# A change to a kernel

A Trainium2 kernel in Tile. Each change is traced through the code before it is run; then its result is given, and at the end why.

## The inputs

From the reference program:

~~~python
D_MODEL = 1024
BATCH = 1
SEQ = 512
DEPTH = 2
WIDTH_A = D_MODEL // 2
HEAD_DIM_A = 64
N_HEADS_A = WIDTH_A // HEAD_DIM_A
DILATED_BRANCHES = ((128, 1), (512, 4), (2048, 16))
ROPE_THETA = 10000.0
WIDTH_R = D_MODEL // 4
N_HEADS_R = 4
V_DIM_R = WIDTH_R // N_HEADS_R
QK_DIM_R = V_DIM_R // 2
RET_CHUNK = 128
WIDTH_G = D_MODEL // 4
N_HEADS_G = 4
V_DIM_G = WIDTH_G // N_HEADS_G
QK_DIM_G = V_DIM_G // 2
GLA_LOW_RANK = 16
GLA_TAU = 16.0
GLA_CHUNK = 64
MIX_WIDTH = WIDTH_A + WIDTH_R + WIDTH_G
PROJ_SIZES = (WIDTH_A, WIDTH_A, WIDTH_A,
              N_HEADS_R * QK_DIM_R, N_HEADS_R * QK_DIM_R, WIDTH_R, WIDTH_R,
              N_HEADS_G * QK_DIM_G, N_HEADS_G * QK_DIM_G, WIDTH_G, WIDTH_G, GLA_LOW_RANK)
PROJ_WIDTH = sum(PROJ_SIZES)
D_FF = 128 * ((8 * D_MODEL // 3 + 127) // 128)
CONV_WIDTH = 3
DEEPNORM_ALPHA = (2 * DEPTH) ** 0.25
DEEPNORM_BETA = (8 * DEPTH) ** -0.25
LN_EPS = 1e-5
HEAD_NORM_EPS = 1e-6
A_WIDTH = 512
A_CONV = 3
B_WIDTH = 512
def setup_inputs(seed=0):
    out = dict(first_inputs(seed))
    for name, value in second_inputs(seed + 1).items():
        if name != "x":
            out[name + "_2"] = value
    return out
def setup_inputs(seed=0):
    import zlib
    import numpy as np
    out = dict(_drawn_inputs(seed))
    spreads = {}
    factors = {'b_alpha': 5.006,
     'mix_scale': 3.635,
     'conv_b': 4.278,
     'ab_conv_b_bias_2': 5.798,
     'ab_ln_g_2': 2.968,
     'ab_ln_b_2': 7.905,
     'diff_lam_2': 2.88,
     'diff_norm_g_2': 3.28,
     'moe_br_g_2': 37.185,
     'moe_br_e_2': 21.751}
    for name, (base, spread) in spreads.items():
        noise = np.random.default_rng([zlib.crc32(name.encode()), seed]).standard_normal(out[name].shape)
        drawn = base * np.exp(spread * noise) if base else spread * noise
        out[name] = jnp.asarray(drawn.astype(out[name].dtype))
    for name, factor in factors.items():
        out[name] = (out[name] * factor).astype(out[name].dtype)
    return out
~~~

## The kernel

This version passes the check below. Parts that the changes do not touch are left out, as marked.

~~~python
import math
from contextlib import ExitStack, nullcontext
from itertools import chain, islice
import numpy as np
import concourse.bacc as _bacc
import concourse.bass as bass
import concourse.tile as tile
from concourse import mybir
from concourse.bass_utils import run_bass_kernel_spmd
F32 = mybir.dt.float32
F32R = mybir.dt.float32r
I32 = mybir.dt.int32
I16 = mybir.dt.int16
U16 = mybir.dt.uint16
BF16 = mybir.dt.bfloat16
U32 = mybir.dt.uint32
AF = mybir.ActivationFunctionType
OP = mybir.AluOpType
AX = mybir.AxisListType
PSUM = bass.MemoryType.PSUM
DRAM = bass.MemoryType.DRAM
T = 512
D = 1024
NT = 4
KD = 8
DFF = 2816
# ... lines 27 to 38 stand in the diff
RND = 12582912.0
NPT = 24
NPP = 3
NP0 = 20
NPD = 5
NPB = 2
def constants():
    f = np.float32
    c = {}
    c["c_ident"] = np.eye(128, dtype=f)
    p = np.arange(128)
    j = np.arange(512)
    sw = np.zeros((128, 128), f)
    sw[p, (p // 32) * 32 + (p % 32 + 16) % 32] = 1.0
    c["c_swap"] = sw
    a, b = p[:, None], p[None, :]
    same = (a // 64) == (b // 64)
    c["c_bt"] = np.stack([((a <= b) & same) / 16.0, ((a > b) & same) / 16.0], 1).astype(f)
    c["c_blk"] = (same / 64.0).astype(f)
    c["c_gmask"] = ((a <= b) & same).astype(np.uint32)
    c["c_bdmask"] = ((p[:, None] // 32) == (np.arange(256)[None, :] // 64)).astype(f)
    d = p[:, None] - (j[None, :] - 384)
    cnt = (d >= 0) * ((d <= 128).astype(np.int64) + (d % 4 == 0) + (d % 16 == 0))
    with np.errstate(divide="ignore"):
        c["c_lnc"] = np.where(cnt > 0, 8.0 * np.log(np.maximum(cnt, 1).astype(np.float64)), NEG).astype(f)
    lg = np.log(1.0 - 2.0 ** (-5.0 - np.arange(4.0)))
    e = j[None, :] - p[:, None]
    dec = np.where(e[None] >= 0, np.exp(lg[:, None, None] * np.maximum(e, 0)[None]), 0.0) * 32 ** -0.5
    c["c_decay"] = np.ascontiguousarray(dec.transpose(1, 0, 2)).astype(f)
    c["c_tri"] = np.stack([(a < b), np.ones_like(a < b)], 1).astype(f)
    c["c_iota"] = np.tile(np.arange(128, dtype=f)[None], (128, 1))
    q = np.arange(64)
    e = q % 32
    pre, left = e < PRE, q >= 32
    key = np.where(pre, -100.0 + 10 * e, e / 64)
    col = np.zeros((128, 24), f)
    col[:64, 0] = -1000.0 * left
    col[:64, 1] = key
    col[:64, 2] = np.where(pre, 0.0, 2.0)
    col[:64, 3] = e
    for jj in range(2):
# ... lines 80 to 86 stand in the diff
    row[:32, 64:96] = 64.0 * np.eye(32)
    row[:, 96:] = 64.0 * np.arange(NB)
    c["c_row"] = row
    c["c_isscale"] = ((np.arange(48) // 8) % 3 == 1).astype(f).reshape(48, 1)
    c["c_desc"] = np.tile(np.concatenate([4.0 - np.arange(4), (32.0 - np.arange(32)) / 64]).astype(f)[None], (128, 1))
    n = np.arange(0, 2048)
    lr = np.log(np.maximum(n, 1).astype(f) / f(16)) / f(math.log(8.0))
    bk = np.where(n < 16, n, np.minimum(16 + (lr * f(16)).astype(np.int32), 31))
    thr = np.array([0] + [int(np.argmax(bk >= b)) for b in range(1, 32)])
    c["c_thr"] = thr[p % 32].astype(f).reshape(128, 1)
    u = np.arange(640)
    dist = 511 - u
    bk = np.where(dist < 16, dist, 15 + (dist[:, None] >= thr[None, 16:]).sum(1))
    c["c_wind"] = np.concatenate([(bk[None] == np.arange(32)[:, None]) & (dist >= 0), np.where(dist >= 0, 0.0, NEG)[None]]).astype(f)
    c["c_cneg"] = np.where(a >= b, 0.0, NEG).astype(f)
    c["c_step"] = np.arange(T, dtype=f)[None]
    c["c_eq4"] = ((p[:, None] // 32) == np.arange(4)[None, :]).astype(f)
    inv = (1.0 / (f(10000.0) ** (np.arange(0, 64, 2, dtype=f) / f(64)))).astype(f)
    ang = (np.arange(T, dtype=f)[:, None] * inv[None, :]).astype(f)
    cr, sr = np.cos(ang).T, np.sin(ang).T
    c["c_ropea"] = np.stack([np.tile(cr, (4, 1)), np.tile(np.concatenate([-sr, sr]), (2, 1))], 1).astype(f)
    inv = (1.0 / (f(10000.0) ** (np.arange(0, 32, 2, dtype=f) / f(32)))).astype(f)
    ang = (np.arange(T, dtype=f)[:, None] * inv[None, :]).astype(f)
    cr = np.concatenate([np.cos(ang).T, np.cos(ang).T])
    sr = np.concatenate([-np.sin(ang).T, np.sin(ang).T])
    c["c_roper"] = np.stack([np.tile(cr, (4, 1)), np.tile(sr, (4, 1))], 1).astype(f)
    return c
def run(gen):
# ... lines 115 to 127 left out
def bcast(ap_row, n):
    return bass.AP(tensor=ap_row.tensor, offset=ap_row.offset, ap=[[0, 128], [1, n]])
# ... lines 130 to 150 left out
class Halves:
# ... lines 152 to 155 left out
    def split(self, engs):
        self.w = [self.K.split(raw[:, :, s * 128:s * 128 + 128], [8, 128], engs[s]) for raw in self.raw for s in range(2)]
    def load(self):
        self.w = []
        for ap in self.cols:
            raw = self.K.load(ap, [8, 256])
            self.w += [self.K.split(raw[:, :, s * 128:s * 128 + 128], [8, 128]) for s in range(2)]
# ... lines 163 to 176 left out
class HybridStart:
# ... lines 178 to 182 left out
    def load(self):
        K = self.K
        self.w = []
        for hf in range(2):
# ... lines 187 to 190 left out
            for q in range(2):
                h, lo = K.split_buf([2, 400])
                K.hilo(h[:, :, :384], lo[:, :, :384], raw[:, q * 2:q * 2 + 2])
                K.hilo(h[:, :, 384:], lo[:, :, 384:], wag[:, q * 2:q * 2 + 2])
                self.w.append((h, lo))
    def tile(self, t):
# ... lines 197 to 200 left out
        for k in range(KD):
            h, lo = self.w[k // 2]
            K.mm3(acc[:, :400], K.xh[:, k, ts], K.xl[:, k, ts], h[:, k % 2], lo[:, k % 2], k == 0, k == KD - 1)
# ... lines 204 to 208 left out
class ModStart:
    lag = 0
    def __init__(self, K, l, hv):
        self.K, self.l, self.hv = K, l, hv
        self.load, self.first, self.fetch, self.split = hv.load, hv.first, hv.fetch, hv.split
    def begin(self, ab, eng=None):
        self.ab = ab
        for i, p in enumerate((1, 0)):
            (eng or self.K.nc.gpsimd).dma_start(ab[:, i], bcast(self.K.mod[self.l][p], D))
# ... lines 218 to 222 left out
class OutProj:
    def __init__(self, K, w, order, scale=None, after=None):
        self.K, self.order, self.scale, self.after = K, order, scale, after
        self.wo = w.rearrange("(k p) n -> p k n", p=128)
        self.ws, self.acc, self.raws, self.ready, self.begun, self.tag = {}, {}, {}, {}, True, None
    def fetch(self, i):
        self.raws[i] = self.K.load(self.wo[:, self.order[i]:self.order[i] + 2], [2, D])
# ... lines 230 to 239 left out
    def weights(self, i):
# ... lines 241 to 243 left out
        for s in range(2):
            self.ws[self.order[i] + s] = self.K.split(raw[:, s], [D])
# ... lines 246 to 261 left out
    def products(self, t, ks, hfs, start, stop):
# ... lines 263 to 267 left out
        for k in ks:
            h, lo = self.ws[k]
            for hf in hfs:
                cs = slice(hf * 512, hf * 512 + 512)
                K.mm3(self.acc[t, hf], K.xh[:, k, ts], K.xl[:, k, ts], h[:, cs], lo[:, cs], start and k == ks[0], stop and k == ks[-1])
# ... lines 273 to 295 left out
class Final:
# ... lines 297 to 299 left out
    def begin(self, ab, eng=None):
        self.g = ab[:, 0:1]
        (eng or self.K.nc.gpsimd).dma_start(self.g[:, 0], bcast(self.K.I["final_norm_g_2"], D))
# ... lines 303 to 305 left out
    def split(self, engs):
        pass
# ... lines 308 to 312 left out
class Kern:
    def __init__(self, ctx, tc, ins, outs, upto=None):
# ... lines 315 to 318 left out
        self.psum = ctx.enter_context(tc.tile_pool(name="psum", bufs=4, space=PSUM))
# ... lines 320 to 327 left out
        self.x = b.tile([128, NT, D], F32, name="x")
# ... lines 329 to 338 left out
        self.dram = ctx.enter_context(tc.tile_pool(name="dram", bufs=1, space=DRAM))
        self.mod = [self.dram.tile([6, D], F32, name="mod%d" % i) for i in range(2)]
# ... lines 341 to 378 left out
    def split(self, src, shape, eng=None):
        h, l = self.split_buf(shape)
        self.hilo(h, l, src, eng)
        return h, l
# ... lines 383 to 399 left out
    def fm_half(self, ps, w, hf):
        ts = slice(hf * 256, hf * 256 + 256)
        for k in range(KD):
            self.mm3(ps[:, ts], w[0][:, k], w[1][:, k], self.xh[:, k, ts], self.xl[:, k, ts], k == 0, k == KD - 1, skip_group_check=True)
# ... lines 404 to 448 left out
    def hybrid(self, l, start):
# ... lines 450 to 453 left out
        else:
            xd = self.dram.tile([T, D], F32, name="xspill%d" % l)
            xsrc = xd.rearrange("(t p) d -> p t d", p=128)
            sc.dma_start(xsrc, self.x)
        with ExitStack() as es:
            pa = es.enter_context(tc.tile_pool(name="attn", bufs=1, reuse_waits="tile"))
# ... lines 460 to 477 left out
            def centered(t, dst, src):
# ... lines 479 to 481 left out
                v.tensor_reduce(m, src, axis=AX.X, op=OP.add)
# ... lines 483 to 487 left out
            def tm_proj(c0, n, dst):
                kper = 2048 // n
                acc = [self.mm("acc") for _ in range(NT)]
                for k0 in range(0, KD, kper):
                    raw = self.load(w_in[:, k0:k0 + kper, c0:c0 + n], [kper, n])
                    for s in range(2):
                        kh = kper // 2
                        h, lo = self.split(raw[:, s * kh:(s + 1) * kh], [kh, n])
                        for t in range(NT):
                            ts = slice(t * 128, (t + 1) * 128)
                            for k in range(kh):
                                kk = k0 + s * kh + k
                                self.mm3(acc[t][:, :n], self.xh[:, kk, ts], self.xl[:, kk, ts], h[:, k], lo[:, k], kk == 0, kk == KD - 1)
# ... lines 501 to 508 left out
            def gla_decays():
# ... lines 510 to 515 left out
                for t in range(NT):
                    ts = slice(t * 128, (t + 1) * 128)
                    nc.tensor.matmul(ps[:, ts], agT[:, ts], wal, start=(t == 0), stop=True, skip_group_check=True)
# ... lines 519 to 526 left out
                for t in range(NT):
                    ts = slice(t * 128, (t + 1) * 128)
                    nc.tensor.matmul(ps[:, ts], la[:, ts], c["c_bt"][:, 0], start=(t == 0), stop=True, skip_group_check=True)
# ... lines 530 to 532 left out
                for t in range(NT):
                    ts = slice(t * 128, (t + 1) * 128)
                    nc.tensor.matmul(ps[:, ts], c["c_bt"][:, 1], la[:, ts], start=(t == 0), stop=True, skip_group_check=True)
# ... lines 536 to 541 left out
            def blocks(c0, n, emit):
                late = None
                for cc in range(0, n, 256):
                    raw = self.load(w_in[:, :, c0 + cc:c0 + cc + 256], [8, 256])
                    for s in range(2):
                        r = emit((cc // 128) + s, self.fm(self.split(raw[:, :, s * 128:(s + 1) * 128], [8, 128])))
# ... lines 548 to 602 left out
            def g_steps():
                sb = [self.mm() for _ in range(4)]
                for t in range(NT):
                    ts = slice(t * 128, (t + 1) * 128)
                    for h in range(4):
                        hs = slice(32 * h, 32 * h + 32)
                        nc.tensor.matmul(sb[h][:, ts], kt[hs, ts], qt[hs, ts], start=(t == 0), stop=True, skip_group_check=True,
# ... lines 610 to 623 left out
                for j in range(2):
                    ps = self.mm("acc")
                    for t in range(NT):
                        ts = slice(t * 128, (t + 1) * 128)
                        for hh in range(2):
                            h = 2 * j + hh
                            nc.tensor.matmul(ps[64 * hh:64 * hh + 64, ts], kv[:, t, 128 + 64 * h:192 + 64 * h], att[:, h, ts],
                                             start=(t == 0), stop=False, skip_group_check=True)
                    for n in range(1, 8):
                        ns = slice(64 * n, 64 * n + 64)
                        nc.tensor.matmul(ps[:, ns], kvm[:, n - 1, 128 * j:128 * j + 128], qt[:, ns], start=False, stop=(n == 7), skip_group_check=True)
# ... lines 635 to 638 left out
            def r_steps():
                acc = [self.mm("acc") for _ in range(2)]
                for k in range(NT):
                    n = 512 - 128 * k
                    sb = [self.mm() for _ in range(4)]
                    for h in range(4):
                        hs = slice(32 * h, 32 * h + 32)
                        nc.tensor.matmul(sb[h][:, :n], kr[hs, k * 128:k * 128 + 128], qr[hs, k * 128:], start=True, stop=True,
# ... lines 647 to 653 left out
                    for h in range(4):
                        hh = h % 2
                        nc.tensor.matmul(acc[h // 2][64 * hh:64 * hh + 64, k * 128:], vr[:, k, 64 * h:64 * h + 64], ps[h][:, :n],
                                         start=(k == 0), stop=(k == NT - 1), skip_group_check=True)
# ... lines 658 to 686 left out
            def pair_pv(j, i, ps, po):
# ... lines 688 to 696 left out
                for k in range(i + 1):
                    for a in range(2):
                        h = 2 * j + a
                        nc.tensor.matmul(po[64 * a:64 * a + 64, qs], va[:, k, 64 * h:64 * h + 64], ps[a][:, k * 128:k * 128 + 128],
                                         start=(i == 0 and k == 0), stop=(i == NT - 1 and k == i), skip_group_check=True)
# ... lines 702 to 749 left out
    def ffn(self, l, nxt):
        nc, tc, I = self.nc, self.tc, self.I
        v, sc, gp = nc.vector, nc.scalar, nc.gpsimd
        with ExitStack() as es:
            pf = es.enter_context(tc.tile_pool(name="ffn", bufs=1, reuse_waits="tile"))
            wk = es.enter_context(tc.tile_pool(name="fwork", bufs=2, reuse_waits="tile"))
            ext = pf.tile([128, 4, 2, 1024], F32R, name="fsplit")
            ext = [(ext[:, i, 0], ext[:, i, 1]) for i in range(4)]
            self.sps = self.sps0 + ext
            ub = pf.tile([128, 6, 512], F32, name="ub")
            self.junk = None
            self.hbufs = [ub[:, 2 * i:2 * i + 2].rearrange("p a b -> p (a b)") for i in range(3)]
            gb = pf.tile([128, 2, D], F32, name="gb")
            gp.dma_start(gb[:, 0], bcast(I["ln1_g"][l], D))
            gp.dma_start(gb[:, 1], bcast(I["ln1_b"][l], D))
            r0 = pf.tile([88, 2, 128], F32, name="cwr")
# ... lines 766 to 785 left out
            gp.dma_start(gb[:, 0], bcast(I["ln2_g"][l], D))
            gp.dma_start(gb[:, 1], bcast(I["ln2_b"][l], D))
            cw = pf.tile([128, 4, 44], F32, name="cw")
# ... lines 789 to 801 left out
            adar = pf.tile([48, 128], F32, name="adar")
            gp.dma_start(adar, I["ada_b_2"][l].rearrange("(a p) -> a p", p=128))
            ng = pf.tile([48, 128], F32, name="ng")
# ... lines 805 to 807 left out
            isc = self.const("c_isscale", [48, 1], F32, pf)
            adac = pf.tile([128, 48], F32, name="adac")
            late = []
            def ada(cb):
# ... lines 812 to 820 left out
                def cols():
                    ps = self.mm()
                    for a in range(4):
                        nc.tensor.matmul(ps[:, a:a + 1], acc[:, a * 128:a * 128 + 128], self.ones, start=(a == 0), stop=True, skip_group_check=True)
# ... lines 825 to 843 left out
            def down_weights(grp):
                ws, nk = [], len(grp)
                for hf in range(2):
                    raw = self.load(wd[:, grp[0]:grp[0] + nk, hf * 512:hf * 512 + 512], [nk, 512])
                    for s in range(nk // 2):
                        ws.append(self.split(raw[:, 2 * s:2 * s + 2], [2, 512]))
# ... lines 850 to 869 left out
            nxt.begin(pf.tile([128, 2, D], F32, name="nab") if l else None)
            early = None if l else self.attn_early(pf)
            todo = None
            for gi, grp in enumerate(groups):
# ... lines 874 to 883 left out
                for j0 in grp[::2] if gi else ():
                    rg, rv = (self.load(a, [8, 256]) for a in columns(j0))
                    for s in range(2):
                        end = j0 + s == grp[-1]
                        cs = slice(s * 128, s * 128 + 128)
                        ug = conv(self.fm(self.split(rg[:, :, cs], [8, 128])), j0 + s, 0)
# ... lines 890 to 897 left out
                        w = self.split(rv[:, :, cs], [8, 128])
# ... lines 899 to 922 left out
    def modulated_steps(self, t, ab):
# ... lines 924 to 933 left out
        nc.vector.tensor_scalar(mv[:, 1:2], mv[:, 0:1], 1.0 / D, 1e-6, op0=OP.mult, op1=OP.add)
# ... lines 935 to 958 left out
    def second(self):
        pool = self.ctx.enter_context(self.tc.tile_pool(name="second", bufs=1))
        self.g = pool.tile([128, D], F32, name="mg")
    def conv_mixers(self, start):
        nc, tc, I = self.nc, self.tc, self.I
        v, sc, gp = nc.vector, nc.scalar, nc.gpsimd
        gp.dma_start(self.g, bcast(self.mod[0][2], D))
        with ExitStack() as es:
            pa = es.enter_context(tc.tile_pool(name="cm", bufs=1, reuse_waits="tile"))
# ... lines 968 to 1019 left out
            def ahead():
# ... lines 1021 to 1024 left out
                if n < 2 * len(chunks):
                    ws.append(self.split(raws[n // 2][:, :, n % 2 * 128:n % 2 * 128 + 128], [8, 128]))
# ... lines 1027 to 1084 left out
    def moe(self, l, op, nxt):
        nc, tc, I = self.nc, self.tc, self.I
        ds, sure = bass.ds, SURE[l]
        v, sc = nc.vector, nc.scalar
        hrow = self.dram.tile([T, D], F32, name="hrow%d" % l)
        xrow = self.dram.tile([T, D], F32, name="xrow%d" % l)
        with ExitStack() as es:
            pa = es.enter_context(tc.tile_pool(name="moe", bufs=1, reuse_waits="tile"))
            gp = nc.gpsimd
            g = self.g
            if op is not None:
                op.prepare()
            xhf, xlf = (z.rearrange("p k t -> p (k t)") for z in (self.xh, self.xl))
            xg = [z[:, 3 * D:].bitcast(F32) for z in (xlf, xhf)]
            keep = pa.tile([128, 4 * NB + 1], F32, name="keep")
            ci, gs, ei, eu = keep[:, :NB].bitcast(I32), keep[:, NB:2 * NB], keep[:1, 2 * NB:3 * NB + 1].bitcast(I32), keep[:1, 3 * NB + 1:].bitcast(I32)
            ys = [pa.tile([128, D], F32, name="y%d" % i) for i in range(2)]
            sg = pa.tile([128, 512], F32, name="sg")
            aT = [pa.tile([128, 2, 4, 128], F32R, name="aT%d" % i) for i in range(2)]
            ext = [pa.tile([128, 2048], F32, name="mring%d" % i) for i in range(NRING)]
            bufs = [b for e in (*ext[:-4], *self.bufs, ext[-1], ext[-3], ext[-4], self.x[:, :2].rearrange("p t d -> p (t d)"),
                                self.x[:, 2:].rearrange("p t d -> p (t d)"), ext[-2]) for b in (e[:, :D], e[:, D:])]
            xT = [b.rearrange("p (k n) -> p k n", n=64) for b in (bufs[-1][:, :512], bufs.pop()[:, 512:])]
            RD = len(bufs)
            ab = ext[-4].rearrange("p (a b) -> p a b", b=D)
            new = Carve(ext[-2])
            self.hbufs, self.junk = [ext[-3][:, :D], ext[-3][:, D:], *ys], [sg.bitcast(BF16)]
            for i, p in enumerate((4, 3)):
                nc.sync.dma_start(ab[:, i], bcast(self.mod[l][p], D))
            W = {}
            regs = {}
            near, far = "o e (p k) n -> p (o e k) n", "o e (k p) n -> p (o e k) n"
            srcs = ((I["moe_w_gate_2"], 2, 512, near), (I["moe_w_up_2"], 2, 512, near), (I["moe_w_down_2"], 1, 1024, far))
# ... lines 1118 to 1129 stand in the diff
                nxt_half = half(s + 1, 0) if s + 1 < len(units) else []
                down = [(s, 2, k) for k in range(4)]
                seq += half(s, 1) + (nxt_half + down if s + 1 < sure else down + nxt_half)
            place = {c: n for n, c in enumerate(seq)}
            def load_chunk(n):
                if n >= len(seq):
                    return
                s, w, ch = seq[n]
                if s < PRE:
                    e, kw = slice(s, s + 1), {}
                else:
                    s = units[s][0]
                    if (s, blk[0]) not in regs:
                        regs[s, blk[0]] = nc.sync.value_load(ei[0:1, s:s + 1], min_val=0, max_val=31)
                    e, kw = ds(regs[s, blk[0]], 1), {"cond": nb[0] > s}
                w, kk, m, rows = srcs[w]
                src = w[l:l + 1, e].rearrange(rows, p=128)
                dst = bufs[n % RD].rearrange("p (a b) -> p a b", b=m)
                nc.sync.dma_start(dst, src[:, ch * kk:ch * kk + kk], **kw)
                W[n] = dst
            nb, blk = [None], [0]
            c = {}
            for n, sh in (("c_tri", [128, 2, 128]), ("c_iota", [128, 128]), ("c_col", [128, 24]), ("c_desc", [128, 36]), ("c_row", [128, 96 + NB])):
                c[n] = new(sh)
                nc.sync.dma_start(c[n], I[n])
            wr = new([128, KD, 36])
            nc.sync.dma_start(wr[:, :, :4], I["moe_wr_g_2"][l].rearrange("(p k) n -> p k n", p=128))
            nc.sync.dma_start(wr[:, :, 4:], I["moe_wr_e_2"][l].rearrange("(p k) n -> p k n", p=128))
# ... lines 1158 to 1174 left out
            def select(t):
# ... lines 1176 to 1178 left out
                v.tensor_reduce(s[:, 0:1], lg[:, t, :4], axis=AX.X, op=OP.max)
                v.scalar_tensor_tensor(r4, lg[:, t, :4], s[:, 0:1], desc[:, :4], op0=OP.is_equal, op1=OP.mult)
                v.tensor_reduce(s[:, 1:2], r4, axis=AX.X, op=OP.max)
# ... lines 1182 to 1192 left out
            hs, lows, rt = {}, {}, {}
# ... lines 1194 to 1199 left out
            def norm(t):
                hs[t] = yield from self.modulated_steps(t, ab)
                sc.dma_start(hrow[t * 128:(t + 1) * 128], hs[t])
            def halves(t):
                hs[t] = h = self.hbufs[self.hn % len(self.hbufs)]
# ... lines 1205 to 1212 left out
                v.tensor_scalar(mv[:, 2:3], mv[:, 0:1], mv[:, 1:2], 1.0 / D, op0=OP.add, op1=OP.mult)
# ... lines 1214 to 1217 left out
                sc.dma_start(hrow[t * 128:(t + 1) * 128], h)
            def turned(t):
                lows[t] = self.make_xT_high(t, hs[t])
            def low(t):
                self.make_xT_low(t, lows[t])
            def router(t):
                rt[t] = ps = self.mm("acc")
                ts = slice(t * 128, (t + 1) * 128)
                for k0 in (0, 4):
                    for k in range(k0, k0 + 4):
                        nc.tensor.matmul(ps[:, :72], self.xh[:, k, ts], wrs[:, k], start=(k == 0), stop=False, skip_group_check=True)
                    for k in range(k0, k0 + 4):
                        nc.tensor.matmul(ps[:, :36], self.xl[:, k, ts], wrs[:, k, :36], start=False, stop=(k == KD - 1), skip_group_check=True)
# ... lines 1231 to 1243 left out
            else:
                ms.enter_context(tc.manual_schedule(engines={mybir.EngineType.PE, mybir.EngineType.SP}))
                acts = {"P": op.tile, "A": add, "N": lambda t: run(norm(t)) if t < NT - 1 else halves(t), "T": turned, "L": low, "R": router,
                        "G": logits, "S": select}
                for a in ORDER.split():
# ... lines 1249 to 1260 left out
            gp.dma_start(g, bcast(self.mod[l][5], D))
# ... lines 1262 to 1264 left out
            def gates():
# ... lines 1266 to 1269 left out
                v.tensor_reduce(z[:, :, 2:3], g3, axis=AX.X, op=OP.add)
# ... lines 1271 to 1275 left out
            px, pc = self.mm(), self.mm()
            for t in range(NT):
                nc.tensor.matmul(pc[:nv, 0:1], m34[:, t], trib[:, 1, 0:1], start=(t == 0), stop=(t == NT - 1))
            for t in range(NT):
                nc.tensor.matmul(px[:, :32], trib[:, 1], m34[:, t, :32], start=(t == 0), stop=(t == NT - 1), skip_group_check=True)
            nc.tensor.matmul(p4, trib[:, 0], m34[:, :, :32], start=True, stop=False, skip_group_check=True)
            for u in range(1, NT):
                nc.tensor.matmul(p4[:, u:], trib[:, 1], m34[:, :NT - u, :32], start=False, stop=(u == NT - 1), skip_group_check=True)
            col, row = c["c_col"], c["c_row"]
# ... lines 1285 to 1288 left out
            v.scalar_tensor_tensor(km, pc[:nv, 0:1], 64.5, col[:nv, 1:2], op0=OP.is_gt, op1=OP.subtract)
            v.scalar_tensor_tensor(k3, px[:, None, :32].to_broadcast(b2), 64.5, row[:, :64].rearrange("p (a e) -> p a e", e=32),
                                   op0=OP.is_gt, op1=OP.subtract)
            v.scalar_tensor_tensor(km, pc[:nv, 0:1], 128.5, km, op0=OP.is_gt, op1=OP.add)
            v.scalar_tensor_tensor(k3, px[:, None, :32].to_broadcast(b2), 128.5, k3, op0=OP.is_gt, op1=OP.add)
            v.tensor_scalar(n, pc[:nv, 0:1], 31.5, 1.0 / 64, op0=OP.add, op1=OP.mult)
            v.tensor_scalar(kx[:, PRE:], kr[:nv, PRE:32], km, None, op0=OP.is_gt)
            v.tensor_scalar(n, n, RND, RND, op0=OP.add, op1=OP.subtract)
            v.tensor_reduce(rank, kx[:, PRE:], axis=AX.X, op=OP.add)
            v.tensor_tensor(kc, km, col[:nv, 0:1], op=OP.add)
            v.tensor_scalar(m2, rank, BIG[0] - 0.5, col[:nv, 2:3], op0=OP.is_lt, op1=OP.mult)
            v.tensor_scalar(m, rank, sum(BIG) - 0.5, col[:nv, 2:3], op0=OP.is_lt, op1=OP.mult)
            v.tensor_scalar(ordb[:, :nv], kr[:nv], kc, 64.0, op0=OP.is_lt, op1=OP.mult)
            v.scalar_tensor_tensor(m, m, col[:nv, 20:21], m2, op0=OP.add, op1=OP.add)
# ... lines 1303 to 1310 left out
            nc.tensor.matmul(p4, nbk, ordb[:, None, :32].to_broadcast([nv, NT, 32]), start=False, stop=True, skip_group_check=True)
            nc.tensor.matmul(px[:, 32:96], nbk, ordb[:, nv:], start=False, stop=True, skip_group_check=True)
            nc.tensor.matmul(px[:nv, 96:97], ordb[:, :nv], nbk[:, 0:1], start=False, stop=True, skip_group_check=True)
# ... lines 1314 to 1318 left out
            v.tensor_tensor(p4, p4, mk, op=OP.add)
            first = px[:nv, 96:97]
            v.scalar_tensor_tensor(end, nbk[:, 0:1], 64.0, first, op0=OP.mult, op1=OP.add)
            ge, io = new([nv, NB], BF16), row[:nv, 96:]
            v.tensor_scalar(ge, io, first, None, op0=OP.is_ge)
            v.scalar_tensor_tensor(ge, io, end, ge, op0=OP.is_lt, op1=OP.mult)
            pi = self.mm()
            nc.tensor.matmul(pi[0:1, :NB], dlb, ge, start=True, stop=True, skip_group_check=True)
            nc.tensor.matmul(pi[0:1, NB:NB + 1], nbk[:, 0:1], trib[:nv, 1, 0:1], start=False, stop=True, skip_group_check=True)
            scratch = self.mm()
            for _ in range(9):
                nc.tensor.matmul(scratch, self.xh[:, 0, :128], self.xh[:, 0], start=True, stop=True)
            od = new([128, 2, NT, 32])
            v.tensor_tensor(od, oh, p4[:, None].to_broadcast([128, 2, NT, 32]), op=OP.mult)
            d8 = new([128, 3, 8])
            v.tensor_reduce(d8[:, 0].rearrange("p (j t) -> p j t", t=NT), od, axis=AX.X, op=OP.add)
            v.tensor_scalar(d8[:, 1], d8[:, 0], -31.5, 1.0 / 64, op0=OP.add, op1=OP.mult)
            v.tensor_scalar(d8[:, 1], d8[:, 1], RND, RND, op0=OP.add, op1=OP.subtract)
            v.scalar_tensor_tensor(d8[:, 2], d8[:, 1], -64.0, d8[:, 0], op0=OP.mult, op1=OP.add)
            v.tensor_copy(ei, pi[0:1, :NB + 1])
            A = sg[:, :256].bitcast(BF16).rearrange("p (i n) -> p i n", n=64)
            new0 = Carve(ys[0])
            B = new0([128, 8, 2, NB], BF16)
            eq, Bg = new0([128, 8, NB], BF16), new0([128, 8, NB], BF16)
            full = [128, 8, NB]
            v.tensor_tensor(eq, c["c_iota"][:, None, :NB].to_broadcast(full), d8[:, 1, :, None].to_broadcast(full), op=OP.is_equal)
            v.tensor_tensor(A, c["c_iota"][:, None, :64].to_broadcast([128, 8, 64]), d8[:, 2, :, None].to_broadcast([128, 8, 64]), op=OP.is_equal)
            for a in range(2):
# ... lines 1347 to 1359 stand in the diff
                for i in range(8):
                    nc.tensor.matmul(pc[hs, :, 1:NB - h], A[:, i], B[:, i, :, 1 + h:], start=False, stop=(i == 7), skip_group_check=True)
                v.tensor_scalar(cf[hs, 1:NB - h], pc[hs, 0, 1:NB - h], 8.0, float(OOB), op0=OP.mult, op1=OP.add)
                v.tensor_tensor(ci[hs, 1:NB - h], pc[hs, 1, 1:NB - h], cf[hs, 1:NB - h], op=OP.add)
            for i in range(8):
                nc.tensor.matmul(ps[0:1, 2 * NB:3 * NB], trib[:, 1, 0:1], eq[:, i], start=False, stop=(i == 7), skip_group_check=True)
            v.tensor_copy(eu, ps[0:1, 2 * NB:3 * NB])
            def weights():
                gates()
                g8 = gt.rearrange("p j t o -> p (j t) o")
                gp3 = new([128, 3, 8, 1], BF16)
                ps = self.mm()
                for a, b in enumerate((Bg, B[:, :, 0], B[:, :, 1])):
                    v.tensor_copy(gp3[:, a], g8)
                    if a < 2:
                        v.tensor_tensor(g8, g8, gp3[:, a], op=OP.subtract)
                    v.tensor_tensor(b, eq, gp3[:, a].to_broadcast(full), op=OP.mult)
                    for i in range(8):
                        for h in range(2):
                            nc.tensor.matmul(ps[64 * h:64 * h + 64, :NB - h], A[:, i], b[:, i, h:], start=(i + a == 0), stop=(i == 7 and a == 2),
                                             skip_group_check=True)
                for h in range(2):
                    hs = slice(64 * h, 64 * h + 64)
                    v.tensor_copy(gs[hs, :NB - h], ps[hs, :NB - h])
            ms.close()
            nb[0] = nc.values_load(ei[0:1, NB:NB + 1], min_val=0, max_val=NB)
            upper = {}
            def pieces(i):
                if i < len(blocks):
                    b, n = blocks[i]
                    if blk[0]:
                        yield slice(0, 64), ci[:64, b:b + 1]
                        return
# ... lines 1393 to 1395 left out
                    with tc.If(upper[c] > least) as more:
                        yield slice(0, 2 * small), ci[:2 * small, b:b + 1]
                    with more.Else():
                        yield slice(0, small), ci[:small, b:b + 1]
            def fetch(i):
                for r, z in pieces(i):
                    gp.indirect_dma_start(out=xg[i % 2][r], out_offset=None, in_=hrow[:, :], in_offset=bass.IndirectOffsetOnAxis(ap=z, axis=0),
                                          bounds_check=T - 1, oob_is_err=False)
            def scatter(i):
                for r, z in pieces(i):
                    gp.indirect_dma_start(out=xrow[:, :], in_=ys[i % 2][r], in_offset=None, out_offset=bass.IndirectOffsetOnAxis(ap=z, axis=0),
                                          bounds_check=T - 1, oob_is_err=False, compute_op=OP.add)
            def rows(i):
                return [z[:, i % 3 * D:i % 3 * D + D].rearrange("p (k n) -> p k n", n=128) for z in (xhf, xlf)]
            banks = [self.mm("acc") for _ in range(4)] + [self.mm("mm") for _ in range(4)]
            free, turns = banks[:6], banks[6:]
            def bank():
                return free.pop(0)
            def transposes(cols, n):
                ps = turns.pop(0)
                turns.append(ps)
                for k, z in enumerate(cols):
                    nc.tensor.transpose(ps[:, k * n:k * n + n], z[:n], self.ident[:n, :n])
                return ps[:, :len(cols) * n].rearrange("p (k n) -> p k n", n=n)
            def hidden():
                return [sg[:, k * 128:k * 128 + 128] for k in range(4)]
            def narrow(s):
                return len(units[s][1]) == 1 and units[s][1][0][1] == 1
            def turn(i):
                if blocks[i][1] == 1:
                    sc.activation(xT[i % 2], transposes([every(xg[i % 2], k) for k in range(KD)], 64), AF.Copy)
                else:
                    xgh, xgl = rows(i)
                    for hf in range(2):
                        ks = slice(hf * 4, hf * 4 + 4)
                        self.hilo(xgh[:, ks], xgl[:, ks], transposes([every(xg[i % 2], hf * 4 + k) for k in range(4)], 128))
                fetch(i + 2)
            def turns_of(s):
                i = index[units[s][1][0][0]]
# ... lines 1435 to 1443 stand in the diff
                if h == 0:
                    G[s] = [[bank() for _ in range(1 if narrow(s) else 2)] for _ in parts]
                for q in (2 * h, 2 * h + 1):
                    n = [place[s, w, q] for w in range(2)]
                    if narrow(s):
                        x, p = xT[index[parts[0][0]] % 2], G[s][0][0]
                        for k in range(2):
                            kk = 2 * q + k
                            for w in range(2):
# ... lines 1453 to 1459 stand in the diff
                                    kk = 2 * q + k
                                    self.mm3(p[w], xgh[:, kk], xgl[:, kk], hi[:, k], lo[:, k], kk == 0, kk == KD - 1)
                    for i in n:
                        load_chunk(i + RD)
            def compute_narrow(s, more):
                (b, _), = units[s][1]
                i0 = index[units[s][1][0][0]]
                p = G[s][0][0]
                sc.activation(sg[:64], p[64:], AF.Silu)
                v.tensor_tensor(sg[:64], sg[:64], p[:64], op=OP.mult)
                free.append(p)
                if more:
                    products(s + 1, 0)
                pT = xT[i0 % 2][:, :4]
                sc.activation(pT, transposes(hidden(), 64), AF.Copy)
                py = bank()
                for k in range(4):
                    i = place[s, 2, k]
                    for hf in range(2):
                        nc.tensor.matmul(py[64 * hf:64 * hf + 64], pT[:, k], W[i][:, 0, hf * 512:hf * 512 + 512], start=k == 0, stop=k == 3,
                                         skip_group_check=True)
                    load_chunk(i + RD)
                y = ys[i0 % 2]
                v.scalar_tensor_tensor(y[:64, :512], py[:64], gs[:64, b:b + 1], g[:64, :512], op0=OP.mult, op1=OP.mult)
                sc.activation(y[:64, 512:], py[64:], AF.Copy)
                v.scalar_tensor_tensor(y[:64, 512:], y[:64, 512:], gs[:64, b:b + 1], g[:64, 512:], op0=OP.mult, op1=OP.mult)
                free.append(py)
                scatter(i0)
            def compute_wide(s, more):
                parts = units[s][1]
                i0 = index[parts[0][0]]
                for j in range(len(parts)):
                    sc.activation(sg, G[s][j][0], AF.Silu)
                    v.tensor_tensor(sg, sg, G[s][j][1], op=OP.mult)
                    free.extend(G[s][j])
                    if more and j == 0:
                        products(s + 1, 0)
                    self.hilo(aT[j][:, 0], aT[j][:, 1], transposes(hidden(), 128))
# ... lines 1498 to 1504 stand in the diff
                            cs = slice(hf * 512, hf * 512 + 512)
                            self.mm3(py[j][hf], aT[j][:, 0, k], aT[j][:, 1, k], h[:, cs], lo[:, cs], k == 0, k == 3)
                for j, (b, _) in enumerate(parts):
                    y = ys[(i0 + j) % 2]
                    for hf in range(2):
                        cs = slice(hf * 512, hf * 512 + 512)
                        v.scalar_tensor_tensor(y[:, cs], py[j][hf], gs[:, b:b + 1], g[:, cs], op0=OP.mult, op1=OP.mult)
                    free.extend(py[j])
                    scatter(i0 + j)
            def compute(s):
                if s >= sure:
                    turns_of(s)
                    products(s, 0)
                more = s + 1 < sure
                if more:
                    turns_of(s + 1)
                products(s, 1)
                (compute_narrow if narrow(s) else compute_wide)(s, more)
            es.enter_context(tc.manual_schedule(engines={mybir.EngineType.PE}))
            weights()
            fetch(1)
            for n in range(RD - 1, RD):
                load_chunk(n)
            turn(0)
            products(0, 0)
            for s in range(sure):
                compute(s)
            def rest(s):
                blk[0] = s + 1
                with tc.If(nb[0] > units[s][0]):
                    compute(s)
                    if s + 1 < len(units):
# ... lines 1537 to 1550 left out
            nxt.begin(ext[k // 2].rearrange("p (a b) -> p a b", b=D), sc)
# ... lines 1552 to 1557 left out
            for t in range(NT):
                if t == 2:
                    self.need(0)
                    nxt.split((v, gp))
# ... lines 1562 to 1577 left out
    def debug_begin(self, s):
        with self.tc.tile_pool(name="dbg", bufs=1) as pool:
            t = pool.tile([128, 3, D], F32, name="dbgt")
# ... lines 1581 to 1590 left out
    def bias_tables(self, posk):
# ... lines 1592 to 1594 left out
        with ExitStack() as es:
            pa = es.enter_context(tc.tile_pool(name="bt", bufs=1))
# ... lines 1597 to 1614 left out
            for a in range(4):
                nc.scalar.dma_start(pq[32 * a:32 * a + 32, :], bass.AP(tensor=pos.tensor, offset=pos.offset + a, ap=[[0, 32], [4, 128]]))
# ... lines 1617 to 1636 left out
    def attn_early(self, pa):
        nc, I, v, gp = self.nc, self.I, self.nc.vector, self.nc.gpsimd
# ... lines 1639 to 1651 left out
        gp.dma_start(pi[:, 128:129], bass.AP(tensor=pos.tensor, offset=pos.offset, ap=[[0, 4], [1, 1]]))
        hi, lo = [pa.tile([4, 130], F32, name="pf%d" % i) for i in range(2)]
# ... lines 1654 to 1658 left out
        def step():
# ... lines 1660 to 1665 left out
            for a in range(2):
                v.tensor_tensor(lm[:, 2 * a], lm[:, 2 * a], lm[:, 2 * a + 1], op=OP.mult)
                v.tensor_reduce(self.la[:, a:a + 1], lm[:, 2 * a], axis=AX.X, op=OP.add)
            v.tensor_scalar(self.dg, self.dg, 1.0 - li, None, op0=OP.mult)
            self.pos_parts(hi, lo, pi)
            z = slice(0, 128)
            v.scalar_tensor_tensor(hi[:, z], hi[:, z], hi[:, 128:129], lo[:, z], op0=OP.subtract, op1=OP.add)
            v.scalar_tensor_tensor(hi[:, z], hi[:, z], lo[:, 128:129], st, op0=OP.subtract, op1=OP.is_equal)
            v.tensor_reduce(lo[:, 129:130], hi[:, z], axis=AX.X, op=OP.min)
            gp.dma_start(fl[:, :4], lo[:, 129:130])
            v.tensor_reduce(fl[:, 4:5], fl[:, :4], axis=AX.X, op=OP.min)
# ... lines 1677 to 1681 left out
    def pos_parts(self, hi, lo, pi):
        n = pi.shape[1]
        self.nc.vector.tensor_copy(hi, pi.bitcast(I16).rearrange("p (n two) -> p n two", two=2)[:, :, 1])
        self.nc.vector.tensor_scalar(hi, hi, 65536.0, None, op0=OP.mult)
        self.nc.vector.tensor_copy(lo, pi.bitcast(U16).rearrange("p (n two) -> p n two", two=2)[:, :, 0])
    def attn_mixers(self, start):
        nc, tc, I = self.nc, self.tc, self.I
        v, sc, gp = nc.vector, nc.scalar, nc.gpsimd
        li = 0.8 - 0.6 * math.exp(-0.3)
        with ExitStack() as es:
# ... lines 1692 to 1708 left out
            h, lo = self.split_buf([8, 128])
            for c0, n, src in ((0, 8, raw[:, :, 32:]), (8, 24, raw[:, :, :24])):
                self.hilo(h[:, :, c0:c0 + n], lo[:, :, c0:c0 + n], src)
            r3 = [z[:, :, 32:].rearrange("p k (a b) -> p k a b", b=32) for z in (h, lo)]
# ... lines 1713 to 1715 left out
            ps = self.fm((h, lo))
# ... lines 1717 to 1720 left out
            nc.sync.dma_start(self.g, bcast(self.mod[1][2], D))
# ... lines 1722 to 1730 left out
    def attn_core(self, general, w_in, qi, ki, wi, wt, identb, la, dg, on):
        nc, tc, I = self.nc, self.tc, self.I
        v, sc, gp = nc.vector, nc.scalar, nc.gpsimd
        nm = "amg" if general else "amf"
        with ExitStack() as es:
            pk = es.enter_context(tc.tile_pool(name=nm + "k", bufs=1))
            if general:
                ki32 = pk.tile([128, 512], I32, name="ki32")
                pos = I["positions_2"]
                gp.dma_start(ki32, bass.AP(tensor=pos.tensor, offset=pos.offset, ap=[[0, 128], [1, 512]]))
# ... lines 1741 to 1750 left out
            pa = es.enter_context(tc.tile_pool(name=nm, bufs=1))
# ... lines 1752 to 1756 left out
            def blocks(c0, n, dst):
                for i in range(0, n, 2):
                    raw = self.load(w_in[:, :, c0 + i * 128:c0 + i * 128 + 256], [8, 256])
                    for s in range(2):
                        ps = self.fm(self.split(raw[:, :, s * 128:s * 128 + 128], [8, 128]))
                        sc.activation(dst[i + s], ps, AF.Copy)
                        yield 1
            def tokens(c0, dst):
                acc = [self.mm("acc") for _ in range(NT)]
                for k0 in (0, 4):
                    raw = self.load(w_in[:, k0:k0 + 4, c0:c0 + 512], [4, 512])
                    for s in range(2):
                        h, lo = self.split(raw[:, 2 * s:2 * s + 2], [2, 512])
                        for t in range(NT):
                            ts = slice(t * 128, t * 128 + 128)
                            for k in range(2):
                                kk = k0 + 2 * s + k
                                self.mm3(acc[t], self.xh[:, kk, ts], self.xl[:, kk, ts], h[:, k], lo[:, k], kk == 0, kk == KD - 1)
# ... lines 1775 to 1777 left out
            def indexer(t):
# ... lines 1779 to 1787 left out
                for h4 in range(2):
                    sb = [self.mm() for _ in range(4)]
                    for h in range(4):
                        hs = slice(32 * h, 32 * h + 32)
                        nc.tensor.matmul(sb[h][:, :n], qi[hs, h4, ts], ki[hs, :n], start=True, stop=True, tile_position=(32 * h, 0))
# ... lines 1793 to 1833 left out
            turn = [h for hs in heads for h in hs]
            tab = {}
            def table(m):
                if not general and m < len(turn):
                    b = wk.tile([128, 512], F32, name="bt", tag="bt", bufs=2 if general else 4)
                    w = self.wtab[turn[m]]
                    gp.dma_start(b, bass.AP(tensor=w.tensor, offset=w.offset + 127, ap=[[639, 128], [1, 512]]))
# ... lines 1841 to 1886 left out
            def values(j, t, ps, po):
# ... lines 1888 to 1891 left out
                for p, dgn in ps:
                    pt = self.mm("acc")
                    for k in range(n // 128):
# ... lines 1895 to 1897 left out
                        else:
                            nc.tensor.matmul(pt[:, ks], p[:, ks], dgn, start=(k == 0), stop=True, skip_group_check=True)
# ... lines 1900 to 1902 left out
                for k in range(n // 128):
                    kw = dict(start=(t == 0 and k == 0), stop=(t == NT - 1 and k == n // 128 - 1), skip_group_check=True)
# ... lines 1905 to 1967 left out
            units = chain(tokens(2856, vd), tokens(1024, vc), blocks(1832, 2, cols(qd, 0, 2)), blocks(2344, 2, cols(kd, 0, 2)),
# ... lines 1969 to 1972 left out
            if general:
                for z in (units, bg):
                    run(z)
            else:
                zip_run(units, bg, 2.9, drain=False)
# ... lines 1978 to 1990 left out
def emit(ctx, tc, ins, outs, upto=None, start=None):
    K = Kern(ctx, tc, ins, outs, upto)
    hs = [HybridStart(K, l) for l in range(2)]
# ... lines 1994 to 2000 left out
    steps = [("", lambda: K.hybrid(0, hs[0])), ("ln2_0", lambda: K.ffn(0, hs[1])), ("", lambda: K.hybrid(1, hs[1])),
# ... lines 2002 to 2006 left out
    if on:
        K.stat = es.enter_context(tc.tile_pool(name="stat", bufs=4))
        hs[0].begin()
        K.load_x()
        hs[0].load()
        hs[0].first()
# ... lines 2013 to 2030 left out
def kernel(**inputs):
# ... lines 2032 to 2039 left out
    out = nc.dram_tensor("out_0_dram", (1, T, D), F32, kind="ExternalOutput").ap()
# ... lines 2041 to 2045 left out
~~~

## The check

Each version is built for the chip and then run in the instruction-level simulator with its race detector on. The run must end, and the outputs must be finite and agree with the reference within bounds. A version can fail by a data race, a semaphore race, a deadlock, NaN or inf, wrong values, a read of memory that it has not written, or a refusal by the build. The simulator fills memory that was never written with NaN and refuses most reads of bytes that still belong to an earlier tile. Tile gives a tile its slot at its first write; tiles of one tag take their slots in the order in which the code first writes them, while other ready work may be reordered; a deadlock over slots is found when the kernel is built.

## Change 1, to the kernel above

~~~diff
--- before.py
+++ after.py
@@ -27,12 +27,12 @@
 NFF = 22
 ALPHA = 4.0 ** 0.25
 NEG = -1.0e30
-NB = 60
+NB = 57
 NRING = 10
-SURE = 26, 28
+SURE = 26, 29
 PRE = 3
 BIG = 2, 2
-SPREAD = 3, 9, 11, 13
+SPREAD = 6, 12, 9, 15
 OOB = 2048
 AHEAD = 2
 ORDER = "P0 A0 N0 P1 T0 A1 L0 N1 P2 R0 T1 A2 G0 L1 N2 S0 P3 R1 T2 N3 L2 G1 S1 R2 G2 S2 T3 L3 R3 G3 S3"
@@ -80,7 +80,7 @@
         for t in range(NT):
             col[:, 4 + NT * jj + t] = (t * 128 + p) // 8 - OOB // 8
             col[:, 12 + NT * jj + t] = p % 8
-    col[:64, 20] = np.where(pre, 2.0, 0.0)
+    col[:64, 20] = np.where(pre, 1.0, 0.0)
     c["c_col"] = col
     row = np.zeros((128, 96 + NB), f)
     row[:, :64] = key + 1000.0 * left
@@ -1118,12 +1118,12 @@
             def half(s, h):
                 return [(s, w, 2 * h + q) for q in range(2) for w in range(2)]
             seq = half(0, 0)
-            b0 = 2 * PRE + 4 * BIG[0]
-            bigs = [(b, ((b, 2), (b + 2, 2))) for b in range(2 * PRE, b0, 4)] + [(b, ((b, 2),)) for b in range(b0, b0 + 2 * BIG[1], 2)]
+            b0 = PRE + 4 * BIG[0]
+            bigs = [(b, ((b, 2), (b + 2, 2))) for b in range(PRE, b0, 4)] + [(b, ((b, 2),)) for b in range(b0, b0 + 2 * BIG[1], 2)]
             units = [(b, ((b, 1),)) for b in range(b0 + 2 * BIG[1], NB)]
             for b, at in zip(bigs, SPREAD):
                 units.insert(at, b)
-            units = [(2 * s, ((2 * s, 2),)) for s in range(PRE)] + units
+            units = [(s, ((s, 1),)) for s in range(PRE)] + units
             blocks = [b for _, u in units for b in u]
             index = {b: i for i, (b, _) in enumerate(blocks)}
             for s in range(len(units)):
@@ -1347,13 +1347,12 @@
                 v.tensor_tensor(B[:, :, a], eq, c["c_col"][:, 4 + 8 * a:12 + 8 * a, None].to_broadcast(full), op=OP.mult)
             ps = self.mm()
             pc, pf = ps[:, :2 * NB].rearrange("p (a b) -> p a b", b=NB), ps[:, 3 * NB:3 * NB + 2]
-            for h in range(2):
-                for i in range(8):
-                    nc.tensor.matmul(pf[64 * h:64 * h + 64], A[:, i], B[:, i, :, h], start=(i == 0), stop=(i == 7), skip_group_check=True)
+            for i in range(8):
+                nc.tensor.matmul(pf[:64], A[:, i], B[:, i, :, 0], start=(i == 0), stop=(i == 7), skip_group_check=True)
             cf = new([128, NB])
-            v.tensor_scalar(cf[:, 0:1], pf[:, 0:1], 8.0, float(OOB), op0=OP.mult, op1=OP.add)
-            v.tensor_tensor(ci[:, 0:1], pf[:, 1:2], cf[:, 0:1], op=OP.add)
-            gp.indirect_dma_start(out=xg[0], out_offset=None, in_=hrow[:, :], in_offset=bass.IndirectOffsetOnAxis(ap=ci[:, 0:1], axis=0),
+            v.tensor_scalar(cf[:64, 0:1], pf[:64, 0:1], 8.0, float(OOB), op0=OP.mult, op1=OP.add)
+            v.tensor_tensor(ci[:64, 0:1], pf[:64, 1:2], cf[:64, 0:1], op=OP.add)
+            gp.indirect_dma_start(out=xg[0][:64], out_offset=None, in_=hrow[:, :], in_offset=bass.IndirectOffsetOnAxis(ap=ci[:64, 0:1], axis=0),
                                   bounds_check=T - 1, oob_is_err=False)
             for h in range(2):
                 hs = slice(64 * h, 64 * h + 64)
@@ -1435,9 +1434,6 @@
                 for j in range(len(units[s][1])):
                     turn(i + j)
             G = {}
-            def split_eng(s, w, q):
-                if (s, w) == (0, 0):
-                    return gp
             def products(s, h):
                 parts = units[s][1]
                 m = nc.tensor.matmul
@@ -1453,7 +1449,7 @@
                                 m(p[64 - 64 * w:128 - 64 * w], x[:, kk], W[n[w]][:, k], start=kk == 0, stop=kk == KD - 1, skip_group_check=True)
                     else:
                         for w in range(2):
-                            hi, lo = self.split(W[n[w]], [2, 512], split_eng(s, w, q))
+                            hi, lo = self.split(W[n[w]], [2, 512])
                             for p, (b, _) in zip(G[s], parts):
                                 xgh, xgl = rows(index[b])
                                 for k in range(2):
@@ -1498,7 +1494,7 @@
                 py = [[bank() for _ in range(2)] for _ in parts]
                 for k in range(4):
                     i = place[s, 2, k]
-                    h, lo = self.split(W[i][:, 0], [D], split_eng(s, 2, k))
+                    h, lo = self.split(W[i][:, 0], [D])
                     load_chunk(i + RD)
                     for j in range(len(parts)):
                         for hf in range(2):
~~~

### Trace

1. The hunks, in order.
 - `NB` 60→57, `SURE` 26,29, `SPREAD` 6,12,9,15: widths of `keep`, `c_row`, `pc`/`pf`, the unit order and the chunk sequence.
 - `col[:64, 20]` 2→1: first-part blocks given to the three preset experts.
 - Units: `b0 = PRE + 4 * BIG[0]`; preset units become `(s, ((s, 1),))`.
 - First gather: the `pf` matmuls write only `pf[:64]`; `cf`, `ci` and `xg[0]` are limited to 64 rows.
 - `split_eng` is removed, with both of its uses.

2. Layout count. `b0` = 3+8 = 11. Bigs are (3: 3,5), (7: 7,9), (11), (13). Narrow blocks run from 11+4 = 15 to 56, so 42 of them. Block slots: 3+12+42 = 57 = `NB`. Formerly 6+12+42 = 60. The count agrees. Preset units keep indices 0..2, so `if s < PRE: e, kw = slice(s, s + 1), {}` still selects experts 0..2.

3. `SPREAD` is not ascending; does an insertion misplace a unit? Insert at 6, then 12, then 9 (pushing the second big to 13), then 15. Final positions are 6, 9, 13 and 15, or 9, 12, 16 and 18 after the presets. All are below 26, so the conditional tail holds only narrow units, and `units[s][0]` ascends there. For `sure` = 26 the last sure unit is narrow number 18, b = 33; for 29 it is number 21, b = 36. Closed.

4. Do the six `free` banks last? Narrow to double wide: `free.append(p)` gives 6, `products(s + 1, 0)` takes 4, `py=bank()` takes 1. Double wide to narrow: 2 free, +2 after j=0, -1 for the next unit, +2 after j=1, giving 5; `py` takes 4. No two wide units are adjacent (9, 12, 16, 18). Closed.

5. Chunk order. `half` still has 4 chunks and down has 4. `compute_narrow` calls `products(s + 1, 0)` before its down loop, matching `nxt_half + down`. `W[n]` is assigned by the load issued when chunk n-RD is consumed. Closed.

6. `xT` is now written at `turn(0)`. Its bytes are the upper half of `ext[-2]`, on which `new = Carve(ext[-2])` also lies. Does `turn(0)` destroy constants? `weights()` is issued before `turn(0)`, its results go to `gs` in `keep`, and the tracked overlap orders the writes after its reads. Printed later uses read `gs`, `ci` and `g`, none carved from there. Closed.

7. Rows 64..127 of `xg[0]` are no longer written by the first gather. Block 0 has n = 1, and `turn` transposes `z[:n]` with n = 64. A later wide block may read rows that its gather skipped; they hold old `xl` contents of the persistent `xlf`, and were already skippable through `oob_is_err=False`. Is `ci[64:,0]` read? Block 0 uses `ci[:64, b:b + 1]` or fewer rows, in both fetch and scatter. Wide blocks start at b = 3. Closed.

8. Split engine. `self.split(W[n[w]], [2, 512])` falls back to `eng=None`, used by other calls. Unit 0 is narrow and never enters that branch. Closed.

9. Column 20. For a preset expert column 2 is 0, so `m` becomes 0+1+0 = 1 block, matching `(s, 1)`; the rest is a left part with key -1000, sorted after the bigs. The lines turning `m` into `nbk` and `mk` are left out, and nothing is concluded about them.

10. The PSUM tile `ps` behind `pc` and `pf`. Columns: `pc` 0..113, counts 114..170, `pf` 171..172, within one 512-column bank. Before, the loop over `h` ran `pf[64 * h:64 * h + 64]` with `start=(i == 0)`: h=0 cleared the bits of quadrants 0 and 1, h=1 those of quadrants 2 and 3. Now only `matmul(pf[:64], ..., start=(i == 0), ...)` remains, with 64 output partitions: quadrants 0 and 1. The Trainium skill (PSUM) states that a `first_mm` matmul clears bits over the whole bank but only on the 32-partition quadrants it writes.

11. Who then begins the group on partitions 64..127? The remaining loop has, for h=1, `hs` = 64..127 and `matmul(pc[hs, :, 1:NB - h], A[:, i], B[:, i, :, 1 + h:], start=False, stop=(i == 7), ...)`. All eight of its matmuls carry `start=False`. The later count matmul writes `ps[0:1, ...]`, also `start=False`. No memset of `ps` stands between `ps = self.mm()` and these lines, which are printed whole. So no start reaches quadrants 2 and 3 during this tile.

12. Are the bits there set? The pool has four buffers per tag and the bank is reused. Recent `mm` tiles are `px`, `pc`, `pi` and `scratch`. `px[:, :32]` is written with stationary `trib[:, 1]` over 128 partitions, and `px[:, 32:96]` likewise: bits set on columns 0..95 of all quadrants. `scratch` sets all 512 columns. The old `pc` and `pi` touch only low quadrants, leaving bits above as still earlier full-width tenants set them. With `ps` the fifth tile of that run, `px`'s bank is the natural slot. The exact slot is not printed, but no candidate is cleared in quadrants 2 and 3 by this code.

13. Numbers, if `ps` takes `px`'s bank. For h=1, i=0 at column 1 of partition 64, the bit is set, so the product is added to the old `px` value, an expert count plus the ordering offsets. The right sum is idx//8-256 for a filled row. Then `v.tensor_scalar(cf[hs, 1:NB - h], pc[hs, 0, ...], 8.0, float(OOB), ...)` multiplies the stale amount by 8, and `ci[hs, ...]` gets a shifted row number, or one beyond `T - 1`. With `scratch` it is a large finite product instead. In h=0 the bits are clear and `ci[:64]` stays right.

14. Who uses `ci[64:, b]`? The full-size branch of wide blocks, such as b = 3, 5, 7: `yield slice(0, 2 * small), ci[:2 * small, b:b + 1]`. Upper-half tokens of the largest experts are gathered from and scatter-added to wrong rows, or dropped by `bounds_check=T - 1`. Their contribution is missing from, or misplaced in, `xrow`.

15. Does anything stop the run earlier? `skip_group_check=True` lifts the group check. Each `pc[hs, ...]` byte read by the vector engine has been written by this tile's matmuls, so the read itself looks owned. The stale addend is finite. A refusal of the accumulation as a use of another tile's bytes is possible; wrong values are the plainer course.

16. Weighing. The layout, banks and ring close. The certain fault is the lost start on partitions 64..127: the upper-half indices accumulate onto an earlier tile's sums. The forecast is finite but wrong outputs, with a stale-data refusal as the second possibility.

Verdict before the run: it gives wrong values (chance of passing: 5 in 100).

### Result

The version read memory that it had not written, or went out of bounds.

~~~text
RuntimeError: Attempt to read data for psum tensor mm_11158 (id: 611) accessed memory that's potentially conflicting with
  - mm_11091 (line 350, 
~~~

## Trying a fix

Steps 10 and 11 found it. Step 15's refusal is what came: `mm_11158` is likely `ps`, and `mm_11091` a PSUM tile whose bytes the h=1 `pc` product would add to. The message is cut after line 350. The `pf[:64]` start cannot reach partitions 64..127.

~~~diff
--- before.py
+++ after.py
@@ -1358,5 +1358,5 @@
                 hs = slice(64 * h, 64 * h + 64)
                 for i in range(8):
-                    nc.tensor.matmul(pc[hs, :, 1:NB - h], A[:, i], B[:, i, :, 1 + h:], start=False, stop=(i == 7), skip_group_check=True)
+                    nc.tensor.matmul(pc[hs, :, 1:NB - h], A[:, i], B[:, i, :, 1 + h:], start=(h == 1 and i == 0), stop=(i == 7), skip_group_check=True)
                 v.tensor_scalar(cf[hs, 1:NB - h], pc[hs, 0, 1:NB - h], 8.0, float(OOB), op0=OP.mult, op1=OP.add)
                 v.tensor_tensor(ci[hs, 1:NB - h], pc[hs, 1, 1:NB - h], cf[hs, 1:NB - h], op=OP.add)
~~~

At h=1, i=0 the start clears quadrants 2 and 3 and writes every `pc` column that the next seven products and both vector reads use. Quadrants 0 and 1 keep `pf` and the h=0 sums, and the counts at row 0 still find clear bits. No space or instruction is added. The remaining risk is a hidden fault in the layout of 57 blocks, in the left-out `nbk` lines or in the larger `SURE`. Chance of passing: 84 in 100.

The patched version passed the check.

The pass confirms that a start on the first h=1 matmul is enough, and that the layout of 57 blocks hid no second fault that this check meets; it was not run on a chip. The patch cures the fault and gives up no overlap and no part of the change. Restoring the h=1 `pf` loop would also begin those quadrants, at the price of eight matmuls that the change meant to drop.

## Why change 1 failed

The deciding rule is the Trainium skill's (PSUM): a matmul without `first_mm` adds wherever the written bit is set, and a `first_mm` clears bits only on the quadrants it writes. Before the change, the h=1 pass of the `pf` loop gave partitions 64 to 127 their start.

On a chip the same rule gives stale sums where bits are set: wrong numbers and no error.

The trace in hindsight. Steps 10 and 11 found the cause. Step 15 ranked the outcomes wrongly: "Each `pc[hs, ...]` byte read by the vector engine has been written by this tile's matmuls, so the read itself looks owned." An accumulating matmul is itself a read of the old PSUM contents, and the check "refuses most reads of bytes that still belong to an earlier tile". With `start=False` on all eight h=1 matmuls, this pointed to a refusal before any output could be compared. `skip_group_check=True` is no evidence that this other check is lifted.

Step 12 was loose in calling `px`'s bank "the natural slot", since other `mm` tiles may come between in left-out lines. Its close, "no candidate is cleared in quadrants 2 and 3 by this code", is false for `px`: the first matmul into `px[:, :32]` has `start=(t == 0)` over 128 partitions and clears the whole bank's bits. Later full-height matmuls set them again only up to column 95, and `px[:nv, 96:97]` likely covers 64 partitions. In that bank the columns of `pc` from 96 up would then be overwritten there, not added to. Step 13 is also wrong to put "an expert count plus the ordering offsets" at column 1 of `px`: the offsets go to `px[:, 32:96]`, so column 1 would hold the expert count alone. Its figures depend on that guess about the bank, and they describe what a chip might do, not what the simulator let happen.

To carry over. When a change narrows or removes a matmul that carried `start=True`, list every quadrant that later `start=False` matmuls into that bank write, and find for each an earlier start, or a memset to zero of what they write; in this simulator an accumulate onto an earlier tile's PSUM bytes can be refused as a read before any value is compared.
